# A change to a kernel

A Trainium2 kernel in raw Bass. Each change is traced through the code before it is run; then its result is given, and at the end why.

## The inputs

From the reference program:

~~~python
D_MODEL = 1024
BATCH = 1
SEQ = 256
DEPTH = 2
N_MIXERS = 2
MIX_WIDTH = 2 * D_MODEL
EPS = 1e-6
MEM_LEN = 256
MEM_HEADS = 4
MEM_WIDTH = MIX_WIDTH // 4
MEM_HEAD_DIM = MEM_WIDTH // MEM_HEADS
SSD_HEAD_DIM = 64
SSD_INNER = MIX_WIDTH - MEM_WIDTH
SSD_HEADS = SSD_INNER // SSD_HEAD_DIM
SSD_GROUPS = 4
SSD_HEADS_PER_GROUP = SSD_HEADS // SSD_GROUPS
SSD_STATE = 128
SSD_CONV = 4
SSD_CHUNK = 128
SSD_CONV_DIM = SSD_INNER + 2 * SSD_GROUPS * SSD_STATE
SSD_IN = SSD_INNER + SSD_CONV_DIM + SSD_HEADS + MEM_WIDTH
SB_HEAD_DIM = 128
SB_WIDTH = MIX_WIDTH - MEM_WIDTH
SB_HEADS = SB_WIDTH // SB_HEAD_DIM
SB_BLOCK = 128
SB_IN = 3 * SB_WIDTH + MEM_WIDTH
FFN_HIDDEN = ((-(-8 * D_MODEL // 3) + 255) // 256) * 256
N_SSD_LAYERS = (DEPTH + 1) // 2
N_SB_LAYERS = DEPTH // 2
kernel_name = "hybrid_ssd_stickbreak_memxattn_trunk"
~~~

The reference program's inputs, by name, type and shape:

~~~text
x: float32 [1, 256, 1024]
mem: float32 [1, 256, 1024]
mix_norm_g: float32 [2, 1024]
ffn_norm_g: float32 [2, 1024]
mem_norm_g: float32 [1024]
mem_w_kv: float32 [2, 1024, 1024]
mem_q_norm_g: float32 [2, 128]
mem_k_norm_g: float32 [2, 128]
ssd_w_in: float32 [1, 1024, 4632]
ssd_conv_w: float32 [1, 4, 2560]
ssd_conv_b: float32 [1, 2560]
ssd_dt_bias: float32 [1, 24]
ssd_a_log: float32 [1, 24]
ssd_d: float32 [1, 24]
ssd_norm_g: float32 [1, 1536]
ssd_w_out: float32 [1, 2048, 1024]
sb_w_in: float32 [1, 1024, 5120]
sb_q_norm_g: float32 [1, 128]
sb_k_norm_g: float32 [1, 128]
sb_w_out: float32 [1, 2048, 1024]
ffn_w_gate_up: float32 [2, 1024, 5632]
ffn_w_down: float32 [2, 2816, 1024]
~~~

## The kernel

This version passes the check below. Parts that the changes do not touch are left out, as marked.

~~~python
from contextlib import ExitStack
import concourse.bass as bass
from concourse import mybir
P = 128
SEQ, D, MEM = 256, 1024, 256
TOK = SEQ // P
KT = D // P
MIX = 2 * D
MEM_W = MIX // 4
MEM_HEADS = 4
INNER = MIX - MEM_W
GROUPS, STATE, HP = 4, 128, 64
HEADS = INNER // HP
HPG = HEADS // GROUPS
GW = INNER // GROUPS
CONV = 4
CONV_DIM = INNER + 2 * GROUPS * STATE
SB_HEADS = INNER // P
FFN = ((-(-8 * D // 3) + 255) // 256) * 256
EPS = 1e-6
FT = CONV_DIM // P
MT = MIX // P
HT = FFN // P
SCALE = float(P) ** -0.5
RING = 4
COLS = 512
UNIT_KT = 4
QM0 = INNER + CONV_DIM
DTQ = (HEADS + MEM_W) // 2
XB = INNER
# ... lines 31 to 37 left out
FFN_BLOCKS = FFN // 256
OUT0_ROWS = [12, 14, 0, 2, 4, 6, 8, 10]
OUT1_ROWS = [0, 2, 4, 6, 8, 10, 12, 14]
DOWN_ROWS = list(range(0, HT, 2))
# ... lines 42 to 49 left out
UNITS = U_DOWN1 + len(DOWN_ROWS)
U_SEG = 17
# ... lines 52 to 59 left out
PLAN = {u: [] for u in range(-1, UNITS)}
def _plan():
    def at(u, *steps):
        PLAN[u] += steps
    def block_end(name):
        names = [n for n, _, _ in IN0]
        if name in names:
            return U_IN0 + 2 * names.index(name) + 1
        return U_IN1 + 2 * [n for n, _, _ in IN1].index(name) + 1
    def input_transposes(u, p):
        at(u, *[("xT", p, t, h) for t in range(TOK) for h in range(2)])
# ... lines 71 to 95 left out
    at(17, ("xsn", 2, 0), ("xsn", 2, 1))
    at(17, ("hT", "km0", 0), ("hT", "km0", 1))
    gc = [(g, c) for g in range(GROUPS) for c in range(TOK)]
    for i in range(len(gc) + 2):
        if 1 <= i <= len(gc):
            at(U_SEG + i, ("seg", *gc[i - 1]))
        if i >= 2:
            g, c = gc[i - 2]
            at(U_SEG + i, ("yd", g, c))
            at(U_SEG + i, ("yo", g) if c else ("st", g))
    at(21, ("hT", "km1", 0), ("hT", "km1", 1))
    def memory_attention(l, u_scores, u_p0, u_o0, u_p1, u_o1):
        for u, (hp, t) in zip(u_scores, [(0, 0), (0, 1), (1, 0), (1, 1)]):
            at(u, ("sc", l, hp, t))
        at(u_p0, ("pT", l, 0), ("pT", l, 1))
        at(u_o0, ("mo", l, 0))
        at(u_p1, ("pT", l, 2), ("pT", l, 3))
        at(u_o1, ("mo", l, 1))
    at(26, ("gate", 0))
    memory_attention(0, (22, 23, 24, 25), 26, 27, 27, 27)
    at(27, ("gate", 1))
    at(28, *[("yT", j) for j in range(3)])
    at(29, *[("yT", j) for j in range(3, 6)])
    input_transposes(U_FFN0 - 1, 1)
    for l, u in ((0, U_FFN0), (1, U_FFN1)):
        for j in range(FFN_BLOCKS):
            at(u + 2 * j + 2, ("ffnT", l, j))
    input_transposes(U_IN1 - 1, 2)
    for n in ("qm1", "k0", "k1", "k2", "q0", "q1", "q2"):
        at(block_end(n) + 2, ("hT", n, 0), ("hT", n, 1))
    u = block_end("v0") + 1
    late = []
    for p in range(SB_HEADS // 2):
        a, b = 2 * p, 2 * p + 1
        at(u, ("z", a), ("z", b))
        at(u + 1, ("C", a), ("C", b))
        late += [(u + 2, ("O", a), ("O", b))]
        u += 2
    for step in late:
        at(*step)
    e = block_end("q2")
    memory_attention(1, (e, e, e + 2, e + 2), e + 4, e + 6, e + 7, e + 8)
    input_transposes(U_FFN1 - 1, 3)
_plan()
NO_BANK = ("gate", "silu", "seg")
USES = {s: i for i, s in enumerate(s for u in sorted(PLAN) for s in PLAN[u] if s[0] not in NO_BANK)}
NAT = {"qm0": ("hT", "qm0", 1), "B": ("xb", 0, 1), "C": ("xb", 1, 1), "xs0": ("xb", 2, 1),
       "xs1": ("xb", 3, 1), "xs2": ("xb", 4, 1), "km0": ("hT", "km0", 1), "km1": ("hT", "km1", 1)}
NAT.update({n: ("hT", n, 1) for n in ("qm1", "k0", "k1", "k2", "q0", "q1", "q2")})
NAT_ORDER = list(NAT)
HEAD_NORMS = [n for n in NAT_ORDER if n[0] in "kq"]
CONV_TILES = [12, 16, 0, 4, 8]
def trunk(nc, x, mem, mix_norm_g, ffn_norm_g, mem_norm_g, mem_w_kv, mem_q_norm_g, mem_k_norm_g,
          ssd_w_in, ssd_conv_w, ssd_conv_b, ssd_dt_bias, ssd_a_log, ssd_d, ssd_norm_g, ssd_w_out,
          sb_w_in, sb_q_norm_g, sb_k_norm_g, sb_w_out, ffn_w_gate_up, ffn_w_down, out):
    F, R, I32 = mybir.dt.float32, mybir.dt.float32r, mybir.dt.int32
    ACT, ALU, AX = mybir.ActivationFunctionType, mybir.AluOpType, mybir.AxisListType
    ctx = ExitStack()
    with ctx:
        def sb(name, shape, dt=F):
            return ctx.enter_context(nc.sbuf_tensor(name, shape, dt))
        def under(specs):
            guards = [nc.sbuf_tensor(*s) for s in specs]
            made = [g.__enter__() for g in guards]
            for g in reversed(guards):
                g.__exit__(None, None, None)
            return made
        UW = UNIT_KT * COLS
# ... lines 164 to 168 left out
        xr = sb("xr", [P, TOK, D])
# ... lines 170 to 176 left out
        ones = sb("ones", [P, P])
        ROWS_A, ROWS_B = 80 + 20 + 8, 16 + 12 + 6
        vrow = sb("vrow", [P, 3, P])
# ... lines 180 to 184 left out
        def cols(n):
            taken[0] += n
            return small[:, taken[0] - n:taken[0]]
        bias_b, alog_b, d_b = cols(HEADS), cols(HEADS), cols(HEADS)
# ... lines 189 to 203 left out
        bcT, xsT, bn, gm, xpad, xdte, seg = under(
            [("bcT", [P, 8, SEQ], F), ("xsT", [P, 4, SEQ], F), ("bn", [P, 4, P], F),
             ("gm", [P, GROUPS, 2, P], F), ("xpad", [P, 2, HPG, P], F), ("xdte", [P, GW], F),
             ("seg", [P, 2, HPG, P], F)])
        oT_hi0 = sb("oT_hi0", [P, MT, SEQ], R)
        oT_lo0 = sb("oT_lo0", [P, MT, SEQ], R)
# ... lines 210 to 218 left out
        memn = zs[:, :, 0:D]
# ... lines 220 to 224 left out
        def qmT(l, h):
            return qmT0[:, h:h + 2, :] if l == 0 else hg[h // 2][:].rearrange("p (a b) t -> p a (b t)", a=2)
        acc = [[ctx.enter_context(nc.psum_tensor(f"acc{i}{j}", [P, COLS], F)) for j in range(2)]
               for i in range(2)]
        bank = [ctx.enter_context(nc.psum_tensor(f"bank{i}", [P, COLS], F)) for i in range(4)]
        cs_rows = nc.dram_tensor("cs_rows", (TOK * GROUPS, HPG * P), F, kind="Internal").ap()
        sems = {}
        def S(name):
            if name not in sems:
                sems[name] = ctx.enter_context(nc.semaphore(name))
            return sems[name]
# ... lines 236 to 240 left out
        bank_read = [S(f"bank_read{i}") for i in range(4)]
        def col_unit(w, c0, width, half):
            rows = w[half * UNIT_KT * P:(half + 1) * UNIT_KT * P, c0:c0 + width]
            return rows.rearrange("(t p) n -> p t n", p=P)
        def gate_up_unit(l, j, half):
            return [col_unit(ffn_w_gate_up[l], g * FFN + j * 256, 256, half) for g in range(2)]
        def row_unit(w, kt):
            return w[kt * P:(kt + 2) * P, :].rearrange("(t p) n -> p t n", p=P)
        SRC = []
# ... lines 250 to 259 left out
        LANDED = []
        for u, (src, _) in enumerate(SRC):
            LANDED.append((LANDED[u - RING] if u >= RING else 0) + 16 * (2 if isinstance(src, list) else 1))
        ENDS = {}
        for i, (name, _, width) in enumerate(IN0):
            ENDS[U_IN0 + 2 * i + 1] = ("block", A_IN0 + i, name, width)
        for i, (name, _, width) in enumerate(IN1):
# ... lines 267 to 277 left out
        def wait_acc(eng, u, j, rows_j=None):
            kind, a = ENDS[u][:2]
            if j == (3 if kind == "rows" else 1):
                eng.wait_ge(unit_used, u + 1)
            else:
                eng.wait_ge(acc_done, done_before[a] + j + 1)
        ROWS_AT = [A_OUT0, A_DOWN0, A_OUT1, A_DOWN1]
        MODE = {}
# ... lines 286 to 294 left out
        def wait_acc_read(eng, a, j):
            eng.wait_ge(acc_free[a % 2], col_free[a] - TOK + j + 1)
        def T(step):
            return bank[USES[step] % 4]
        def wait_full(eng, step):
            eng.wait_ge(bank_full[USES[step] % 4], USES[step] // 4 + 1)
        def wait_read(eng, step):
            eng.wait_ge(bank_read[USES[step] % 4], USES[step] // 4 + 1)
        def filled(step, ins):
            ins.then_inc(bank_full[USES[step] % 4], 1)
        def read(step, ins):
            ins.then_inc(bank_read[USES[step] % 4], 1)
        BLOCK_ACC = {n: A_IN0 + i for i, (n, _, _) in enumerate(IN0)}
        BLOCK_ACC.update({n: A_IN1 + i for i, (n, _, _) in enumerate(IN1)})
        def natb(name):
            return nat[NAT_ORDER.index(name) % 2]
        def each(ap, n):
            return ap.unsqueeze(2).broadcast_to([P, ap.shape[1], n])
        def whole(ap, k):
            return ap.unsqueeze(1).broadcast_to([P, k, ap.shape[1]])
        def heads_of(c, g, n=HPG, first=0):
            at = c * HEADS + g * HPG + first
            return slice(at, at + n)
        def conv_w(j, ft):
            return vcol[:, j * FT + ft:j * FT + ft + 1]
        def conv_b(ft):
            return vcol[:, 80 + ft:81 + ft]
        MIX_G = ROWS_A + ROWS_B
        XT_GAIN = [MIX_G, ROWS_A, MIX_G + KT, ROWS_A + KT, 100]
        NORM_G = ROWS_A + 16
        MQ, MK, SQ_, SK_ = ROWS_A + 28, ROWS_A + 30, ROWS_A + 32, ROWS_A + 33
        def xt_index(step):
            if step[0] == "memT":
                return 4 + 2 * step[1] + step[2]
            _, p, t, h = step
            return (0 if p == 0 else 4 + 4 * p) + 2 * t + h
        SC_ORDER = [(l, hp, t) for l in range(2) for hp in range(2) for t in range(TOK)]
        block = ctx.enter_context(nc.Block())
        @block.sync
        def _(sp):
            def small_loads():
                rows = [(0, 0, ssd_conv_w[0].rearrange("j (f p) -> (j f) p", p=P)),
                        (0, 80, ssd_conv_b[0].rearrange("(f p) -> f p", p=P)),
                        (0, 100, mem_norm_g.rearrange("(f p) -> f p", p=P)),
                        (1, 0, ffn_norm_g.rearrange("l (f p) -> (l f) p", p=P)),
                        (1, 16, ssd_norm_g[0].rearrange("(f p) -> f p", p=P)),
                        (1, 28, mem_q_norm_g), (1, 30, mem_k_norm_g), (1, 32, sb_q_norm_g), (1, 33, sb_k_norm_g)]
                for b, r, v in rows:
                    sp.dma_start(vrow[r:r + v.shape[0], b, :], v).then_inc(S("vectors_landed"), 16)
                for dst, v in ((bias_b, ssd_dt_bias), (alog_b, ssd_a_log), (d_b, ssd_d)):
                    sp.dma_start(dst, v.broadcast_to([P, HEADS])).then_inc(S("head_vectors_landed"), 16)
                for t in range(TOK):
                    sp.dma_start(memn[:, t, :], mem[0, t * P:(t + 1) * P, :]).then_inc(S("mem_landed"), 16)
            def cs_out():
                wait_read(sp, ("csT",))
                sp.dma_start(cs_rows.rearrange("k (h t) -> (k h) t", h=HPG),
                             vrow[0:TOK * HEADS, 2, :]).then_inc(S("cs_rows_written"), 16)
            def decays_in(i):
                g, c = i // TOK, i % TOK
                sp.wait_ge(S("cs_rows_written"), 16)
                if i >= 2:
                    wait_full(sp, ("yd", g - 1, c))
                k = c * GROUPS + g
                sp.dma_start(seg[:, i % 2].rearrange("p h t -> p (h t)"),
                             cs_rows[k:k + 1, :].broadcast_to([P, HPG * P])).then_inc(S(f"decays_landed{i % 2}"), 16)
            for u in range(UNITS):
                if u == 2:
                    sp.wait_ge(S("x_landed0"), 16)
                if u == RING:
                    small_loads()
                src, n = SRC[u]
                if u >= RING:
                    sp.wait_ge(unit_used, u - RING + 1)
                srcs = src if isinstance(src, list) else [src]
                dst = raw[u % RING][:, 0:n].rearrange("p (t g n) -> p t g n", t=srcs[0].shape[1], g=len(srcs))
                for g, part in enumerate(srcs):
                    sp.dma_start(dst[:, :, g, :], part).then_inc(raw_landed[u % RING], 16)
                if u == 4 + RING:
                    cs_out()
                if U_SEG <= u - RING < U_SEG + TOK * GROUPS:
                    decays_in(u - RING - U_SEG)
        @block.gpsimd
        def _(pool):
            made = [0]
            def link(ins):
                made[0] += 1
                ins.then_inc(S("pool_seq"), 1)
                pool.wait_ge(S("pool_seq"), made[0])
            link(nc.gpsimd.memset(ones[:], 1.0))
            for m, op, cm, step in ((ident, ALU.is_equal, 1, -1), (tle, ALU.is_ge, -1, 1),
                                    (tlt, ALU.is_gt, -1, 1), (tgt, ALU.is_gt, 1, -1)):
                nc.gpsimd.affine_select(out=m[:], in_=ones[:], compare_op=op, fill=0.0, base=0,
                                        pattern=[[step, P]], channel_multiplier=cm).then_inc(S("masks"), 1)
            nc.gpsimd.memset(xpad[:].rearrange("p c h n -> p (c h n)"), 0.0).then_inc(S("xpad_clear"), 1)
            pool.wait_ge(S("xpad_clear"), 1)
            def scan_inputs(g, c):
                if g == 0 and c == 0:
                    for j in range(3):
                        for t in range(TOK):
                            wait_read(pool, ("xsn", j, t))
                    pool.wait_ge(S("dtdte"), 1)
                if g:
                    wait_full(pool, ("yd", g - 1, c))
                xg = y[:, c, g * GW:(g + 1) * GW].rearrange("p (j e n) -> p j e n", e=2, n=HP)
                xp = xpad[:, c].rearrange("p (j e) n -> p j e n", e=2)
                dg = dt[:, heads_of(c, g)].rearrange("p (j e) -> p j e", e=2)
                for e in range(2):
                    last = nc.gpsimd.tensor_tensor(xp[:, :, e, e * HP:(e + 1) * HP], xg[:, :, e, :],
                                                   each(dg[:, :, e], HP), ALU.mult)
                last.then_inc(S("xpad"), 1)
                if c == 0:
                    if g:
                        wait_full(pool, ("st", g - 1))
                    nc.gpsimd.tensor_tensor(xdte[:].rearrange("p (h n) -> p h n", n=HP),
                                            y[:, 0, g * GW:(g + 1) * GW].rearrange("p (h n) -> p h n", n=HP),
                                            each(dte[:, heads_of(0, g)], HP), ALU.mult).then_inc(S("xdte"), 1)
                pool.wait_ge(S("xpad"), 2 * g + c + 1)
                pool.wait_ge(S("xdte"), g + 1)
                yg = y[:, c, g * GW:(g + 1) * GW].rearrange("p (h n) -> p h n", n=HP)
                nc.gpsimd.tensor_tensor(yg, yg, each(d_b[:, heads_of(0, g)], HP), ALU.mult).then_inc(S("skip"), 1)
            def diag_mask(buf, s):
                v = buf[:, s].rearrange("p (b t) -> p b t", t=P)[:, 0:3:2, :]
                return nc.gpsimd.tensor_tensor(v, v, whole(tlt[:], 2), ALU.mult)
            for u in range(-1, UNITS):
                for step in PLAN[u]:
                    kind = step[0]
                    if kind == "seg":
                        scan_inputs(step[1], step[2])
                    elif kind == "yo":
                        g = step[1]
                        wait_read(pool, ("yd", g, 1))
                        wait_read(pool, step)
                        yg = y[:, 1, g * GW:(g + 1) * GW]
                        nc.gpsimd.tensor_tensor(yg, yg, yoff[:], ALU.add).then_inc(S("y_whole"), 1)
                    elif kind == "z":
                        wait_read(pool, step)
                        diag_mask(spb, step[1] % 2).then_inc(S("sp_masked"), 1)
                    elif kind == "C":
                        pool.wait_ge(S("w_exp"), step[1] + 1)
                        diag_mask(lsb, step[1] % 4).then_inc(S("w_masked"), 1)
        @block.scalar
        def _(act):
            made = [0]
            def link(ins):
                made[0] += 1
                ins.then_inc(S("act_seq"), 1)
                act.wait_ge(S("act_seq"), made[0])
            def f(out_, in_, func=ACT.Copy, **k):
                return nc.scalar.activation(out_, in_, func, **k)
            act.dma_start(vrow[0:16, 2, :], mix_norm_g.rearrange("l (f p) -> (l f) p", p=P)).then_inc(S("gain_landed"), 16)
            for t in range(TOK):
                act.dma_start(xr[:, t, :], x[0, t * P:(t + 1) * P, :]).then_inc(S(f"x_landed{t}"), 16)
            act.preload_act_table_set("natural_log_exp_and_others")
            split_at = [0]
            def split_to(u):
                while split_at[0] < min(u, UNITS):
                    v = split_at[0]
                    n = SRC[v][1]
                    act.wait_ge(raw_landed[v % RING], LANDED[v])
                    f(hi[v % RING][:, 0:n], raw[v % RING][:, 0:n]).then_inc(hi_ready, 1)
                    split_at[0] += 1
            ssq_sums = [0]
            def sum_squares(p, src):
                i = ssq_sums[0]
                for t in range(TOK):
                    f(sq[:], src[:, t, :], ACT.Square, accum_out=ssq_x[:, t:t + 1]).then_inc(S("x_ssq"), 1)
                    act.wait_ge(S("x_ssq"), TOK * i + t + 1)
                ssq_sums[0] += 1
# ... lines 463 to 499 left out
            def dt_scan():
                act.wait_ge(S("dt_biased"), 1)
                link(f(dta, dtv, ACT.Abs))
                link(f(dta, dta, ACT.Exp, scale=-1.0))
                f(dta, dta, ACT.Ln, bias=1.0).then_inc(S("dt_log"), 1)
                act.wait_ge(S("head_vectors_landed"), 48)
                f(alog_b, alog_b, ACT.Exp).then_inc(S("dt_log"), 1)
            def step_xT(step):
                i = xt_index(step)
                mem_ = step[0] == "memT"
                t, h = step[-2:]
                dst = (mT_hi if mem_ else aT_hi)[:, 4 * h:4 * h + 4, t * P:(t + 1) * P]
                act.wait_ge(S("hg"), i + 1)
                f(dst, hg[i % 2][:]).then_inc(S("aT_hi"), 1)
            def conv_first(i, h):
                step, n = ("xb", i, h), 2 * i + h
                ft = CONV_TILES[i] + 2 * h
                wait_full(act, step)
                if n >= 2:
                    act.wait_ge(S("conv_silu"), n - 1)
                for q in range(2):
                    last = f(conv[n % 2][:, q, :], T(step)[:, q * SEQ:(q + 1) * SEQ], ACT.Identity,
                             scale=conv_w(3, ft + q), bias=conv_b(ft + q))
                last.then_inc(S("conv_first"), 1)
            def conv_silu(i, h):
                wait_read(act, ("xb", i, h))
                if i >= 3 and h == 0:
                    wait_full(act, ("xsn", i - 3, 1))
                dst = bcT[:, 4 * i + 2 * h:4 * i + 2 * h + 2, :] if i < 2 else xsT[:, 2 * h:2 * h + 2, :]
                f(dst, conv[h][:], ACT.Silu).then_inc(S("conv_silu"), 1)
            def steps(step):
                kind = step[0]
                if kind in ("xT", "memT"):
                    step_xT(step)
                elif kind == "cs":
                    wait_read(act, step)
                    f(dte, dte, ACT.Exp).then_inc(S("cs_exp"), 1)
                    f(ecs, cs[:, HEADS:2 * HEADS], ACT.Exp).then_inc(S("cs_exp"), 1)
                elif kind == "hT":
                    _, name, h = step
# ... lines 540 to 567 left out
                elif kind == "st":
                    g = step[1]
                    wait_full(act, step)
                    if g:
                        wait_full(act, ("yo", g - 1))
                    read(step, f(state[:], T(step)[:, 0:GW]))
                elif kind == "gate":
                    half = step[1]
                    s = slice(0, 2 * COLS) if half == 0 else slice(2 * COLS, INNER)
                    for t in range(TOK):
                        f(zs[:, t, s], zs[:, t, s], ACT.Silu).then_inc(S("z_silu"), 1)
                    for g in (2 * half, 2 * half + 1):
                        act.wait_ge(S("gated"), g + 1)
                        for t in range(TOK):
                            at = 4 * half + 2 * t + g % 2
                            f(sq[:, 0:GW], y[:, t, g * GW:(g + 1) * GW], ACT.Square,
                              accum_out=ssqy[:, at:at + 1]).then_inc(S("y_ssq"), 1)
                            act.wait_ge(S("y_ssq"), TOK * g + t + 1)
                elif kind == "yT":
# ... lines 587 to 603 left out
                elif kind == "pT":
                    _, l, h = step
                    wait_full(act, step)
                    if h >= 2:
                        wait_full(act, ("mo", l, 0))
                    read(step, f(pmT[l][:, h % 2].rearrange("p m t -> p (m t)"), T(step)[:]))
                elif kind == "mo":
# ... lines 611 to 636 left out
                    f(b, b, ACT.Exp).then_inc(S("w_exp"), 1)
                elif kind == "O":
                    wait_full(act, step)
                    f(oT_hi1[:, step[1], :], T(step)[:, 0:SEQ]).then_inc(S("O_hi"), 1)
            for u in range(-1, UNITS):
                if ("xT", 0, 0, 0) in PLAN[u] or u in ENDS and ENDS[u][0] == "rows":
                    if u == UNITS - 1:
                        break
                    for t in range(TOK):
                        split_to(u + 2 + t)
                        for step in PLAN[u]:
                            if step[0] == "xT" and step[2] == t:
                                steps(step)
                    split_to(u + 4)
                    if u == -1:
                        for t in range(TOK):
                            act.wait_ge(S(f"x_landed{t}"), 16)
                        sum_squares(0, xr)
                    else:
                        i = ENDS[u][2]
                        act.wait_ge(S("x_added"), 4 * (i + 1))
                        sum_squares(i + 1, xr)
                    if u in (U_FFN0 - 1, U_FFN1 - 1):
                        act.preload_act_table_set("silu_and_others")
                    continue
                split_to(u + 3)
                if u in ENDS:
                    kind, a = ENDS[u][:2]
                    if kind == "block":
                        end_block(u, a, *ENDS[u][2:])
                        if ENDS[u][2] == "dtq0":
                            dt_scan()
                    elif kind == "ffn":
                        l, j = ENDS[u][2:]
                        if j == 0:
                            act.wait_ge(S("rstd"), 3 + 2 * l)
                        for t in range(TOK):
                            wait_acc(act, u, t)
                            f(sg[:, j % 2, t, :], acc[a % 2][t][:, 0:256], ACT.Silu,
                              scale=rstd_x[2 * l + 1][:, t:t + 1]).then_inc(S("gate_silu"), 1)
                for step in PLAN[u]:
                    steps(step)
                if u == 3:
                    act.wait_ge(S("mem_landed"), 32)
                    sum_squares(4, memn)
            for t in range(TOK):
                for h in range(2):
                    act.wait_ge(S("x_added"), 13 + 2 * t + h)
                    c = slice(h * COLS, (h + 1) * COLS)
                    act.dma_start(out[0, t * P:(t + 1) * P, c], xr[:, t, c]).then_inc(S("out_written"), 16)
            act.wait_ge(S("out_written"), 64)
        @block.vector
        def _(dve):
            made = [0]
            def link(ins):
                made[0] += 1
                ins.then_inc(S("dve_seq"), 1)
                dve.wait_ge(S("dve_seq"), made[0])
            v = nc.vector
            split_at = [0]
            def split_to(u):
                while split_at[0] < min(u, UNITS):
                    w = split_at[0]
                    n = SRC[w][1]
                    dve.wait_ge(hi_ready, w + 1)
                    v.tensor_tensor(lo[w % RING][:, 0:n], raw[w % RING][:, 0:n],
                                    hi[w % RING][:, 0:n].bitcast(F), ALU.subtract).then_inc(lo_ready, 1)
                    split_at[0] += 1
            def rsqrt(dst, ssq, n, count, done, nth):
                a, h, t = v8[:, 0:n], h8[:, 0:n], t8[:, 0:n]
                link(v.tensor_scalar(a, ssq, 1.0 / count, EPS, ALU.mult, ALU.add))
# ... lines 708 to 718 left out
            def row_norm(p, i):
                dve.wait_ge(S("x_ssq"), TOK * i)
                rsqrt(rstd_x[p], ssq_x, 2, D, S("rstd"), i)
            def input_tile(first):
                halves = [first[:-1] + (h,) for h in range(2)]
                mem_, t = first[0] == "memT", first[-2]
                for h, step in enumerate(halves):
                    g0 = XT_GAIN[4 if mem_ else step[1]] + 4 * h
                    wait_full(dve, step)
                    v.tensor_tensor(hg[h][:], T(step)[:].rearrange("p (k t) -> p k t", k=4),
                                    each(vcol[:, g0:g0 + 4], P), ALU.mult).then_inc(S("hg"), 1)
                for h, step in enumerate(halves):
                    sl = (slice(None), slice(4 * h, 4 * h + 4), slice(t * P, (t + 1) * P))
                    dve.wait_ge(S("aT_hi"), xt_index(step) + 1)
                    read(step, v.tensor_tensor((mT_lo if mem_ else aT_lo)[sl], hg[h][:],
                                               (mT_hi if mem_ else aT_hi)[sl].bitcast(F), ALU.subtract))
            def steps(step):
                kind = step[0]
                if kind == "par" and step[1] == 0:
# ... lines 738 to 748 left out
                elif kind == "cs":
# ... lines 750 to 752 left out
                    dve.wait_ge(S("cs_exp"), 2)
                    v.tensor_tensor(dte, dte, dt[:, 0:HEADS], ALU.mult).then_inc(S("dtdte"), 1)
                elif kind == "xb":
                    _, i, h = step
# ... lines 757 to 804 left out
                elif kind == "gate":
                    half = step[1]
                    dve.wait_ge(S("z_silu"), TOK * (half + 1))
                    dve.wait_ge(S("y_whole"), 2 * half + 2)
                    for g in (2 * half, 2 * half + 1):
                        s = slice(g * GW, (g + 1) * GW)
                        v.tensor_tensor(y[:, :, s], y[:, :, s], zs[:, :, s], ALU.mult).then_inc(S("gated"), 1)
                    dve.wait_ge(S("y_ssq"), TOK * 2 * (half + 1))
                    ryh = ry[:, 4 * half:4 * half + 4]
                    rsqrt(ryh, ssqy[:, 4 * half:4 * half + 4], 4, GW, S("y_rstd"), half + 1)
# ... lines 815 to 838 left out
                elif kind == "mo":
                    _, l, hp = step
                    dve.wait_ge(S("mo_hi"), 2 * l + hp + 1)
                    s = slice(12 + 2 * hp, 14 + 2 * hp)
                    read(step, v.tensor_tensor(oT_lo[l][:, s, :].rearrange("p h t -> p (h t)"), T(step)[:],
# ... lines 844 to 871 left out
            def head_norm(name):
                i = HEAD_NORMS.index(name)
                dve.wait_ge(S("squares"), i + 1)
                link(v.reduce_sum(ssq8, sq[:].rearrange("p (h n) -> p h n", n=P), axis=AX.X))
                rsqrt(r8, ssq8, 8, P, S("head_rstd"), i + 1)
                b = natb(name)[:].rearrange("p t (h n) -> p (t h) n", n=P)
                v.tensor_tensor(b, b, each(r8, P), ALU.mult).then_inc(S("nat_normed"), 1)
            for u in range(-1, UNITS):
                rows = u in ENDS and ENDS[u][0] == "rows"
                if u == -1 or rows:
                    if u == -1:
                        steps(("par", 0))
                    i = ENDS[u][2] + 1 if rows else 0
                    split_to(u + 2)
                    for t in range(TOK):
                        for h in range(2 if rows else 0):
                            wait_acc(dve, u, 2 * t + h)
                            xs_ = xr[:, t, h * COLS:(h + 1) * COLS]
                            v.tensor_tensor(xs_, acc[(ENDS[u][1] + t) % 2][h][:], xs_,
                                            ALU.add).then_inc(S("x_added"), 1)
                        split_to(u + 2 + t)
                        if u < UNITS - 1:
                            input_tile(("xT", i, t, 0))
                    if u < UNITS - 1:
                        split_to(u + 4)
                        row_norm(i, i + 2 if i else 1)
                    continue
                split_to(u + 3)
                if u in ENDS:
                    kind, a = ENDS[u][:2]
                    name = ENDS[u][2]
                    if kind == "block" and name == "dtq0":
                        dve.wait_ge(S("head_vectors_landed"), 48)
                        for t in range(TOK):
                            wait_acc_read(dve, a, t)
                        b2 = dtv.rearrange("p (t h) -> p t h", t=TOK)
                        v.tensor_tensor(b2, b2, whole(bias_b, TOK), ALU.add).then_inc(S("dt_biased"), 1)
                        dve.wait_ge(S("dt_log"), 2)
                        link(v.scalar_tensor_tensor(dt, dtv, 0.0, dta, ALU.max, ALU.add))
                        v.scalar_tensor_tensor(da.rearrange("p (t h) -> p t h", t=TOK),
                                               dt.rearrange("p (t h) -> p t h", t=TOK), -1.0,
                                               whole(alog_b, TOK), ALU.mult, ALU.mult).then_inc(S("da"), 1)
                    elif kind == "block" and (name in HEAD_NORMS or name == "dtq1"):
                        head_norm("qm0" if name == "dtq1" else name)
                    elif kind == "ffn":
                        l, j = ENDS[u][2:]
                        n = FFN_BLOCKS * l + j
                        if j >= 2:
                            wait_full(dve, ("ffnT", l, j - 2))
                        for t in range(TOK):
                            dve.wait_ge(S("gate_silu"), TOK * n + t + 1)
                            v.scalar_tensor_tensor(un[:, j % 2, t, :], acc[a % 2][t][:, 256:512],
                                                   rstd_x[2 * l + 1][:, t:t + 1], sg[:, j % 2, t, :],
                                                   ALU.mult, ALU.mult).then_inc(acc_free[a % 2], 1)
                for step in PLAN[u]:
                    steps(step)
                if u == 3:
                    row_norm(4, 2)
        @block.tensor
        def _(pe):
            mm = nc.tensor.matmul
            def begin(step):
                i = USES[step]
                if i >= 4:
                    pe.wait_ge(bank_read[i % 4], i // 4)
                return bank[i % 4]
            def tr(dst, src):
                return nc.tensor.transpose(dst, src, ident[:])
            def products(ps, stat_hi, stat_lo, mov_hi, mov_lo, first, last):
                mm(ps, stat_hi, mov_lo, start=first, stop=False)
                mm(ps, stat_hi, mov_hi, start=False, stop=False)
                return mm(ps, stat_lo, mov_hi, start=False, stop=last)
            def wait_acc_free(a, j):
                b = a - 2
                if b < 0:
                    return
                if b in MODE:
                    _, i, t = MODE[b]
                    pe.wait_ge(S("x_added"), 4 * i + 2 * t + j + 1)
                else:
                    wait_acc_read(pe, b, j)
            def col_products(u, a, half, t, width, act_hi, act_lo):
                s = u % RING
                pe.wait_ge(lo_ready, u + 1)
                if half == 0:
                    wait_acc_free(a, t)
                for k in range(UNIT_KT):
                    kt = half * UNIT_KT + k
                    tt, w = slice(t * P, (t + 1) * P), slice(k * width, (k + 1) * width)
                    last = products(acc[a % 2][t][:, 0:width], act_hi[:, kt, tt], act_lo[:, kt, tt],
                                    hi[s][:, w], lo[s][:, w], kt == 0, kt == KT - 1)
                return last
# ... lines 964 to 976 left out
            def steps(step):
# ... lines 978 to 981 left out
                if kind == "par" and step[1] == 0:
                    pe.wait_ge(S("gain_landed"), 16)
                    pe.wait_ge(S("masks"), 4)
                    last = nc.tensor.transpose(b[:, 0:16], vrow[0:16, 2, :], ident[0:16, 0:16])
                elif kind == "par":
                    pe.wait_ge(S("vectors_landed"), 144)
                    pe.wait_ge(S("masks"), 4)
                    nc.tensor.transpose(b[:, 0:ROWS_A], vrow[0:ROWS_A, 0, :], ident[0:ROWS_A, 0:ROWS_A])
                    last = nc.tensor.transpose(b[:, P:P + ROWS_B], vrow[0:ROWS_B, 1, :], ident[0:ROWS_B, 0:ROWS_B])
                elif kind == "xT":
                    _, p, t, h = step
                    if p == 0:
                        pe.wait_ge(S(f"x_landed{t}"), 16)
                    else:
                        pe.wait_ge(S("x_added"), 4 * (p - 1) + 2 * t + h + 1)
                    for k in range(4):
                        last = tr(b[:, k * P:(k + 1) * P], xr[:, t, (4 * h + k) * P:(4 * h + k + 1) * P])
                elif kind == "memT":
                    _, t, h = step
                    pe.wait_ge(S("mem_landed"), 32)
                    for k in range(4):
                        last = tr(b[:, k * P:(k + 1) * P], memn[:, t, (4 * h + k) * P:(4 * h + k + 1) * P])
                elif kind == "cs":
                    pe.wait_ge(S("da"), 1)
# ... lines 1006 to 1017 left out
                elif kind == "xb":
                    _, i, h = step
                    name = ["B", "C", "xs0", "xs1", "xs2"][i]
                    wait_acc_read_all(BLOCK_ACC[name])
                    for q in range(2):
                        for t in range(TOK):
# ... lines 1024 to 1067 left out
                elif kind == "sc":
                    _, l, hp, t = step
                    for h in range(2):
                        wait_read(pe, ("hT", f"km{l}", h))
                        wait_read(pe, ("hT", f"qm{l}", h))
                    for h in range(2):
                        hh = 2 * hp + h
# ... lines 1075 to 1083 left out
                elif kind == "mo":
                    _, l, hp = step
                    wait_acc_read_all(BLOCK_ACC[f"vm{l}"])
                    for h in range(2):
                        wait_read(pe, ("pT", l, 2 * hp + h))
                    for h in range(2):
                        c0 = (2 * hp + h) * P
# ... lines 1091 to 1099 left out
                elif kind == "z":
                    h = step[1]
                    for n in ("k", "q"):
                        wait_read(pe, ("hT", f"{n}{h // 4}", h % 4 // 2))
                    mm(b[:, 0:SEQ], kT[:, h, 0:P], qT[:, h, :], start=True, stop=True)
                    last = mm(b[:, SEQ:SEQ + P], kT[:, h, P:SEQ], qT[:, h, P:SEQ], start=True, stop=True)
# ... lines 1106 to 1112 left out
                elif kind == "O":
# ... lines 1114 to 1116 left out
                    if h % 4 == 0:
                        wait_acc_read_all(BLOCK_ACC[f"v{h // 4}"])
                    mm(b[:, 0:SEQ], vn[:, 0, h * P:(h + 1) * P], w[:, 0:SEQ], start=True, stop=False)
                    last = mm(b[:, P:SEQ], vn[:, 1, h * P:(h + 1) * P], w[:, SEQ:SEQ + P], start=False, stop=True)
                filled(step, last)
            def wait_acc_read_all(a):
                for t in range(TOK):
                    wait_acc_read(pe, a, t)
            def inputs_ready(p, t):
                for h in range(2):
                    wait_read(pe, ("memT", t, h) if p == 4 else ("xT", p, t, h))
            def column_phase(u0, a0, p, widths, memory=()):
                for i, width in enumerate(widths):
                    u, a = u0 + 2 * i, a0 + i
                    operand = (mT_hi, mT_lo) if i in memory else (aT_hi, aT_lo)
                    if i == 0:
                        inputs_ready(p, 0)
                        col_products(u, a, 0, 0, width, *operand)
                        for h in range(2):
                            steps(("xT", p, 1, h))
                        col_products(u + 1, a, 1, 0, width, *operand).then_inc(acc_done, 1)
                        inputs_ready(p, 1)
                        col_products(u, a, 0, 1, width, *operand).then_inc(unit_used, 1)
                        for step in PLAN[u]:
                            steps(step)
                        col_products(u + 1, a, 1, 1, width, *operand).then_inc(unit_used, 1)
                        for step in PLAN[u + 1]:
                            steps(step)
                        continue
                    if memory and i == min(memory):
                        for t in range(TOK):
                            inputs_ready(4, t)
                    for half in range(2):
                        last = col_products(u + half, a, half, 0, width, *operand)
                        if half == 1:
                            last.then_inc(acc_done, 1)
                        col_products(u + half, a, half, 1, width, *operand).then_inc(unit_used, 1)
                        for step in PLAN[u + half]:
                            steps(step)
            def row_phase(u0, a0, p, rows, needs, act_hi, act_lo):
                def part(i, t):
                    return row_products(u0 + i, a0, rows[i], t, i == 0, i == len(rows) - 1, act_hi, act_lo)
                n = len(rows)
                for i in range(n - 2):
                    for step in needs(rows[i]):
                        wait_read(pe, step)
                    part(i, 0)
                    part(i, 1).then_inc(unit_used, 1)
                    for step in PLAN[u0 + i]:
                        steps(step)
                for i in (n - 2, n - 1):
                    for step in needs(rows[i]):
                        wait_read(pe, step)
                    part(i, 0)
                part(n - 2, 1).then_inc(unit_used, 1)
                for h in range(2 if p else 0):
                    steps(("xT", p, 0, h))
                part(n - 1, 1).then_inc(unit_used, 1)
            for step in PLAN[-1]:
                if step[:1] + step[2:3] != ("xT", 1):
                    steps(step)
            column_phase(U_IN0, A_IN0, 0, [b[2] for b in IN0], [i for i, b in enumerate(IN0) if b[0][1:2] == "m"])
            row_phase(U_OUT0, A_OUT0, 1, OUT0_ROWS,
                      lambda kt: [("mo", 0, (kt - 12) // 2)] if kt >= 12 else [("yT", kt // 2)], oT_hi0, oT_lo0)
            column_phase(U_FFN0, A_FFN0, 1, [COLS] * FFN_BLOCKS)
            row_phase(U_DOWN0, A_DOWN0, 2, DOWN_ROWS, lambda kt: [("ffnT", 0, kt // 2)], uT_hi, uT_lo)
            column_phase(U_IN1, A_IN1, 2, [b[2] for b in IN1])
            row_phase(U_OUT1, A_OUT1, 3, OUT1_ROWS,
                      lambda kt: [("mo", 1, (kt - 12) // 2)] if kt >= 12 else [("O", kt), ("O", kt + 1)],
                      oT_hi1, oT_lo1)
            column_phase(U_FFN1, A_FFN1, 3, [COLS] * FFN_BLOCKS)
            row_phase(U_DOWN1, A_DOWN1, None, DOWN_ROWS, lambda kt: [("ffnT", 1, kt // 2)], uT_hi, uT_lo)
_INS = ["x", "mem", "mix_norm_g", "ffn_norm_g", "mem_norm_g", "mem_w_kv", "mem_q_norm_g", "mem_k_norm_g",
        "ssd_w_in", "ssd_conv_w", "ssd_conv_b", "ssd_dt_bias", "ssd_a_log", "ssd_d", "ssd_norm_g", "ssd_w_out",
        "sb_w_in", "sb_q_norm_g", "sb_k_norm_g", "sb_w_out", "ffn_w_gate_up", "ffn_w_down"]
def kernel(**inputs):
# ... lines 1193 to 1197 left out
    for name in _INS:
        a = np.ascontiguousarray(inputs[name])
        arrays[f"in_{name}"] = a
        args.append(nc.dram_tensor(f"in_{name}", a.shape, mybir.dt.from_np(a.dtype), kind="ExternalInput").ap())
    out = nc.dram_tensor("out", (1, SEQ, D), mybir.dt.float32, kind="ExternalOutput").ap()
# ... lines 1203 to 1205 left out
~~~

## The check

Each version is built for the chip and then run in the instruction-level simulator with its race detector on. The run must end, and the outputs must be finite and agree with the reference within bounds. A version can fail by a data race, a semaphore race, a deadlock, NaN or inf, wrong values, a read of memory that it has not written, or a refusal by the build. The simulator fills memory that was never written with NaN and refuses most reads of bytes that still belong to an earlier tile. The race detector takes semaphore waits and drains, with what follows from them, as order. Queue order serves between TensorE's matmuls and transposes, except in the row-tile case below; on another engine it does not order a compute instruction's write after an earlier compute instruction's read, whatever the distance. It also counts as data races, when nothing orders them, two engines on one PSUM bank and 32-partition quadrant, reads included; two matmuls from different row tiles of one tiling mode into one bank and quadrant; and two Pool instructions in which different Q7 cores both read or both write the same 16 partitions, the cores being counted from each operand's start partition. A wait on an engine's compute instruction covers its earlier compute instructions. Most reads of SBUF or PSUM bytes last written under another tensor's name are refused, padding included.

## Change 1, to the kernel above

~~~diff
--- before.py
+++ after.py
@@ -103,19 +103,19 @@
             g, c = gc[i - 2]
             at(U_SEG + i, ("yd", g, c))
             at(U_SEG + i, ("yo", g) if c else ("st", g))
-    at(21, ("hT", "km1", 0), ("hT", "km1", 1))
-    def memory_attention(l, u_scores, u_p0, u_o0, u_p1, u_o1):
+    def memory_attention(l, u_scores, u_p, u_o):
         for u, (hp, t) in zip(u_scores, [(0, 0), (0, 1), (1, 0), (1, 1)]):
             at(u, ("sc", l, hp, t))
-        at(u_p0, ("pT", l, 0), ("pT", l, 1))
-        at(u_o0, ("mo", l, 0))
-        at(u_p1, ("pT", l, 2), ("pT", l, 3))
-        at(u_o1, ("mo", l, 1))
+        for hp in range(2):
+            at(u_p[2 * hp], ("pT", l, 2 * hp))
+            at(u_p[2 * hp + 1], ("pT", l, 2 * hp + 1))
+            at(u_o[hp], ("mo", l, hp))
+    memory_attention(0, (21, 22, 23, 24), (23, 24, 25, 26), (25, 27))
     at(26, ("gate", 0))
-    memory_attention(0, (22, 23, 24, 25), 26, 27, 27, 27)
     at(27, ("gate", 1))
     at(28, *[("yT", j) for j in range(3)])
     at(29, *[("yT", j) for j in range(3, 6)])
+    at(30, ("hT", "km1", 0), ("hT", "km1", 1))
     input_transposes(U_FFN0 - 1, 1)
     for l, u in ((0, U_FFN0), (1, U_FFN1)):
         for j in range(FFN_BLOCKS):
@@ -134,10 +134,11 @@
     for step in late:
         at(*step)
     e = block_end("q2")
-    memory_attention(1, (e, e, e + 2, e + 2), e + 4, e + 6, e + 7, e + 8)
+    memory_attention(1, (e, e, e + 2, e + 2), (e + 4, e + 4, e + 7, e + 7), (e + 6, e + 8))
     input_transposes(U_FFN1 - 1, 3)
 _plan()
 NO_BANK = ("gate", "silu", "seg")
+EARLY = ("seg",)
 USES = {s: i for i, s in enumerate(s for u in sorted(PLAN) for s in PLAN[u] if s[0] not in NO_BANK)}
 NAT = {"qm0": ("hT", "qm0", 1), "B": ("xb", 0, 1), "C": ("xb", 1, 1), "xs0": ("xb", 2, 1),
        "xs1": ("xb", 3, 1), "xs2": ("xb", 4, 1), "km0": ("hT", "km0", 1), "km1": ("hT", "km1", 1)}
@@ -332,19 +333,10 @@
         block = ctx.enter_context(nc.Block())
         @block.sync
         def _(sp):
-            def small_loads():
-                rows = [(0, 0, ssd_conv_w[0].rearrange("j (f p) -> (j f) p", p=P)),
-                        (0, 80, ssd_conv_b[0].rearrange("(f p) -> f p", p=P)),
-                        (0, 100, mem_norm_g.rearrange("(f p) -> f p", p=P)),
-                        (1, 0, ffn_norm_g.rearrange("l (f p) -> (l f) p", p=P)),
-                        (1, 16, ssd_norm_g[0].rearrange("(f p) -> f p", p=P)),
-                        (1, 28, mem_q_norm_g), (1, 30, mem_k_norm_g), (1, 32, sb_q_norm_g), (1, 33, sb_k_norm_g)]
-                for b, r, v in rows:
-                    sp.dma_start(vrow[r:r + v.shape[0], b, :], v).then_inc(S("vectors_landed"), 16)
-                for dst, v in ((bias_b, ssd_dt_bias), (alog_b, ssd_a_log), (d_b, ssd_d)):
-                    sp.dma_start(dst, v.broadcast_to([P, HEADS])).then_inc(S("head_vectors_landed"), 16)
-                for t in range(TOK):
-                    sp.dma_start(memn[:, t, :], mem[0, t * P:(t + 1) * P, :]).then_inc(S("mem_landed"), 16)
+            def x_in(t):
+                for h in range(2):
+                    c = slice(h * COLS, (h + 1) * COLS)
+                    sp.dma_start(xr[:, t, c], x[0, t * P:(t + 1) * P, c]).then_inc(S(f"x_landed{t}{h}"), 16)
             def cs_out():
                 wait_read(sp, ("csT",))
                 sp.dma_start(cs_rows.rearrange("k (h t) -> (k h) t", h=HPG),
@@ -358,10 +350,11 @@
                 sp.dma_start(seg[:, i % 2].rearrange("p h t -> p (h t)"),
                              cs_rows[k:k + 1, :].broadcast_to([P, HPG * P])).then_inc(S(f"decays_landed{i % 2}"), 16)
             for u in range(UNITS):
-                if u == 2:
-                    sp.wait_ge(S("x_landed0"), 16)
+                if u in (0, 2):
+                    x_in(u // 2)
                 if u == RING:
-                    small_loads()
+                    for t in range(TOK):
+                        sp.dma_start(memn[:, t, :], mem[0, t * P:(t + 1) * P, :]).then_inc(S("mem_landed"), 16)
                 src, n = SRC[u]
                 if u >= RING:
                     sp.wait_ge(unit_used, u - RING + 1)
@@ -375,16 +368,22 @@
                     decays_in(u - RING - U_SEG)
         @block.gpsimd
         def _(pool):
-            made = [0]
-            def link(ins):
-                made[0] += 1
-                ins.then_inc(S("pool_seq"), 1)
-                pool.wait_ge(S("pool_seq"), made[0])
-            link(nc.gpsimd.memset(ones[:], 1.0))
+            nc.gpsimd.memset(ones[:], 1.0).then_inc(S("ones_made"), 1)
+            pool.wait_ge(S("ones_made"), 1)
             for m, op, cm, step in ((ident, ALU.is_equal, 1, -1), (tle, ALU.is_ge, -1, 1),
                                     (tlt, ALU.is_gt, -1, 1), (tgt, ALU.is_gt, 1, -1)):
                 nc.gpsimd.affine_select(out=m[:], in_=ones[:], compare_op=op, fill=0.0, base=0,
                                         pattern=[[step, P]], channel_multiplier=cm).then_inc(S("masks"), 1)
+            rows = [(0, 0, ssd_conv_w[0].rearrange("j (f p) -> (j f) p", p=P)),
+                    (0, 80, ssd_conv_b[0].rearrange("(f p) -> f p", p=P)),
+                    (0, 100, mem_norm_g.rearrange("(f p) -> f p", p=P)),
+                    (1, 0, ffn_norm_g.rearrange("l (f p) -> (l f) p", p=P)),
+                    (1, 16, ssd_norm_g[0].rearrange("(f p) -> f p", p=P)),
+                    (1, 28, mem_q_norm_g), (1, 30, mem_k_norm_g), (1, 32, sb_q_norm_g), (1, 33, sb_k_norm_g)]
+            for b, r, v in rows:
+                pool.dma_start(vrow[r:r + v.shape[0], b, :], v).then_inc(S("vectors_landed"), 16)
+            for dst, v in ((bias_b, ssd_dt_bias), (alog_b, ssd_a_log), (d_b, ssd_d)):
+                pool.dma_start(dst, v.broadcast_to([P, HEADS])).then_inc(S("head_vectors_landed"), 16)
             nc.gpsimd.memset(xpad[:].rearrange("p c h n -> p (c h n)"), 0.0).then_inc(S("xpad_clear"), 1)
             pool.wait_ge(S("xpad_clear"), 1)
             def scan_inputs(g, c):
@@ -442,8 +441,6 @@
             def f(out_, in_, func=ACT.Copy, **k):
                 return nc.scalar.activation(out_, in_, func, **k)
             act.dma_start(vrow[0:16, 2, :], mix_norm_g.rearrange("l (f p) -> (l f) p", p=P)).then_inc(S("gain_landed"), 16)
-            for t in range(TOK):
-                act.dma_start(xr[:, t, :], x[0, t * P:(t + 1) * P, :]).then_inc(S(f"x_landed{t}"), 16)
             act.preload_act_table_set("natural_log_exp_and_others")
             split_at = [0]
             def split_to(u):
@@ -650,7 +647,8 @@
                     split_to(u + 4)
                     if u == -1:
                         for t in range(TOK):
-                            act.wait_ge(S(f"x_landed{t}"), 16)
+                            for h in range(2):
+                                act.wait_ge(S(f"x_landed{t}{h}"), 16)
                         sum_squares(0, xr)
                     else:
                         i = ENDS[u][2]
@@ -660,6 +658,9 @@
                         act.preload_act_table_set("silu_and_others")
                     continue
                 split_to(u + 3)
+                for step in PLAN[u]:
+                    if step[0] in EARLY:
+                        steps(step)
                 if u in ENDS:
                     kind, a = ENDS[u][:2]
                     if kind == "block":
@@ -675,7 +676,8 @@
                             f(sg[:, j % 2, t, :], acc[a % 2][t][:, 0:256], ACT.Silu,
                               scale=rstd_x[2 * l + 1][:, t:t + 1]).then_inc(S("gate_silu"), 1)
                 for step in PLAN[u]:
-                    steps(step)
+                    if step[0] not in EARLY:
+                        steps(step)
                 if u == 3:
                     act.wait_ge(S("mem_landed"), 32)
                     sum_squares(4, memn)
@@ -897,6 +899,9 @@
                         row_norm(i, i + 2 if i else 1)
                     continue
                 split_to(u + 3)
+                for step in PLAN[u]:
+                    if step[0] in EARLY:
+                        steps(step)
                 if u in ENDS:
                     kind, a = ENDS[u][:2]
                     name = ENDS[u][2]
@@ -924,7 +929,8 @@
                                                    rstd_x[2 * l + 1][:, t:t + 1], sg[:, j % 2, t, :],
                                                    ALU.mult, ALU.mult).then_inc(acc_free[a % 2], 1)
                 for step in PLAN[u]:
-                    steps(step)
+                    if step[0] not in EARLY:
+                        steps(step)
                 if u == 3:
                     row_norm(4, 2)
         @block.tensor
@@ -991,7 +997,7 @@
                 elif kind == "xT":
                     _, p, t, h = step
                     if p == 0:
-                        pe.wait_ge(S(f"x_landed{t}"), 16)
+                        pe.wait_ge(S(f"x_landed{t}{h}"), 16)
                     else:
                         pe.wait_ge(S("x_added"), 4 * (p - 1) + 2 * t + h + 1)
                     for k in range(4):
@@ -1172,9 +1178,15 @@
                 for h in range(2 if p else 0):
                     steps(("xT", p, 0, h))
                 part(n - 1, 1).then_inc(unit_used, 1)
+            def keep_warm(n):
+                for _ in range(n):
+                    mm(bank[3][:, 0:P], ones[:], ones[:], start=True, stop=True)
+            pe.wait_ge(S("ones_made"), 1)
+            keep_warm(12)
             for step in PLAN[-1]:
                 if step[:1] + step[2:3] != ("xT", 1):
                     steps(step)
+            keep_warm(10)
             column_phase(U_IN0, A_IN0, 0, [b[2] for b in IN0], [i for i, b in enumerate(IN0) if b[0][1:2] == "m"])
             row_phase(U_OUT0, A_OUT0, 1, OUT0_ROWS,
                       lambda kt: [("mo", 0, (kt - 12) // 2)] if kt >= 12 else [("yT", kt // 2)], oT_hi0, oT_lo0)
~~~

### Trace

1. Hunks in order.
- Plan: `hT km1` moves from unit 21 to 30. Layer 0 `sc` moves to 21..24, `pT` to 23, 24, 25, 26, and `mo` to 25 and 27. Layer 1 keeps its units. `USES`, and so the banks, shift.
- `EARLY = ("seg",)` is new.
- Sync: `x_in` loads `xr` in halves on `x_landed{t}{h}`, `small_loads` goes, and the `mem` loads stay at `u == RING`.
- Pool: `link` goes and `ones_made` comes in. The loads of `vrow`, `bias_b`, `alog_b` and `d_b` now issue from Pool.
- Scalar: the x loads go, and four x waits replace two.
- Scalar and Vector: `seg` steps run before the block end.
- Tensor: `xT` waits on its own half, and `keep_warm` writes `bank[3][:, 0:P]`.

2. x loads. `x_in(0)` issues at u=0 and `x_in(1)` at u=2. Does each reader wait on its own bytes? `xT` with p=0 reads `xr[:, t, (4*h+k)*P...]`, which for h=1 is columns 512..1023, the half written by `c = slice(h*COLS, (h+1)*COLS)`. It waits on `x_landed{t}{h}` at 16, with one DMA per semaphore. Scalar's Square pass waits on all four. The removed `sp.wait_ge(S("x_landed0"), 16)` only paced the queue, since raw slots 2 and 3 are fresh at u=2 and 3.

3. Small loads on Pool. There are nine `vrow` DMAs, 9*16 = 144, which matches `vectors_landed` 144. Three more give 48, which matches `head_vectors_landed` 48. The dtype does not change, and plain copies from GpSimd are allowed. Pool itself reads `d_b` in `scan_inputs` behind `dtdte`. That increment comes from Vector after its `head_vectors_landed` 48 wait, so the read is covered. Pool's `link` had one use, now `ones_made`.

4. `keep_warm`. Is `bank[3]` live? The start of `_plan` is left out. If `PLAN[-1]` is `par 0` and the four `xT` steps, their uses are 0,1,2,3,4. The Tensor prologue skips t=1, so banks 0,1,2 are filled and bank 3 is first used by `xT 0 1 0`, later on the same queue. Operands are fp32 SBUF, the output is 128 fp32 columns in one bank, and `ones` is waited on. TensorE writes to `bank[3]` keep their order, all on full row tiles, and nothing reads the dummy product.

5. `hT km1` at 30. Widths suggest fourteen first-phase blocks (the table is left out), hence units 0..27, with the output phase at 28..35. `row_phase` runs `PLAN` for its first six units, 28..33, so 30 is issued. `km1` has index 7 in `NAT_ORDER`, nat slot 1. The next user of that slot is `k0`, index 9, in the second input phase. The only printed consumer is `sc` with l=1, which is later.

6. `seg` early. The seg bodies on Scalar and Vector are left out. `seg` index k runs at unit 18+k and reuses slot k%2 after `yd` index k-2, which Tensor issues at unit 17+k, one unit before. Both engines move the step alike, so no printed cycle appears.

7. Attention order. Does `mo 0 0` still follow its inputs? Unit 25 has `seg`, `yd 3 0`, `st 3`, `mo 0 0`, `pT 2`. `pT 0` and `pT 1` are at 23 and 24, after `sc 0 1` at 22. `pT 2` reuses `pmT` slot 0 and waits for `mo 0` to be full, which comes earlier in the plan. `mo` needs block `vm0`; its position is left out, though the counts leave room before 25.

8. Destination of `mo`. It writes `oT_hi` and `oT_lo`, slices `12 + 2*hp` to `14 + 2*hp`. `under(...)` allocates tensors, releases them, and `oT_hi0` and `oT_lo0` are made next, over the same bytes. Offsets per partition, with HPG = 6 and GW = 384:
- `bcT` 0..8191
- `xsT` 8192..12287
- `bn` 12288..14335
- `gm` 14336..18431
- `xpad` 18432..24575
- `xdte` 24576..26111
- `seg` 26112..32255, so slot 0 is 26112..29183 and slot 1 is 29184..32255
- `oT_hi0` 0..16383 and `oT_lo0` 16384..32767

9. `mo 0 0` touches slices 12 and 13. The hi part is 12288..14335, which is `bn`. The lo part is 16384+12288 = 28672..30719, the end of seg slot 0 and the first 1536 bytes (three heads) of seg slot 1. Is `seg` dead by then?

10. The scan loop runs i = 0..9. `seg` gc[i-1] is at 17+i: first at 18, last `(3,1)` at 25. `yd` gc[i-2] is at 17+i: first `(0,0)` at 19, a middle trip i=5 gives `(1,1)` at 22, and the last, i=9, gives `(3,1)` at unit 26. Slot use follows `seg[:, i % 2]` with i = 2g+c, so `(3,1)` sits in slot 1. `decays_in` holds a refill until `wait_full(sp, ("yd", g - 1, c))`, so `yd` is the reader of that slot. The last `yd` therefore reads slot 1 at unit 26, after `mo 0 0` at unit 25. Before the change `mo 0 0` stood at 27, behind that `yd` on Tensor.

11. Does any wait hold the Vector write back? Vector's `mo` waits on `mo_hi`, produced by Scalar from the filled bank. That covers Tensor work up to `mo 0 0`, namely `yd 3 0` and `st 3`, so slot 0 and `bn` are finished. It does not cover `yd 3 1`.

12. Does any wait order Tensor's `yd 3 1` against that write? In `USES`, `mo 0 0` is n, `pT 2` is n+1 and `yd 3 1` is n+2. Its `begin` waits for the read of use n-2, which is `yd 3 0`. Unit 26 products wait `lo_ready` 27, which `split_to(27)` at Vector's unit 24 already gives, and on block accumulators read at unit 23. Step 7's `pT 2` adds no Tensor wait on the `mo` read. The write to `oT_lo0` and the read of `seg` slot 1 are unordered.

13. The rest. `mo 0 1` at 27 covers the first half of `gm` and the end of `seg`, and follows `yd 3 1` on Tensor, so it closes. `gate` after `pT 3` at 26 touches `zs`, `y` and `sq` only.

14. The fault is the overlay. Vector's low half of `mo 0 0` lands in seg slot 1 with no semaphore between it and the last `yd`. Had the write been ordered before the read, the read would meet bytes written under `oT_lo0`; since nothing orders the pair, the race detector should name it as a data race. A refusal for another tensor's bytes is the nearest alternative. The left-out `yd` operands are the remaining doubt, small given the `decays_in` guard. The version is expected to fail with a data race.

Verdict before the run: it fails with a data race (chance of passing: 5 in 100).

### Result

The version failed with a data race.

~~~text
RaceCondition: Single-core race (core 0)
WRITE(oT_lo0) without proper synchronization with prior op READ(seg) which is PE instruction #874, but this WRITE is only synchronized with PE instructions through #845.
Prior Instruction I-4096 :  PE Matmult wait:S[xpad]>=8 out=[dt.float32@bank1_set:[[512, 128], [1, 128]]] in=[dt.float32@xpad_set+768:[[1536, 128], [1, 128]], dt.float32@seg_set+768:[[1536, 128], [1, 128]]] start_tensor_calc=True stop_tensor_calc=False tile_size=(128, 128) tile_position=(0, 0) 
Current Instruction I-2011 : DVE TensorTensor wait:S[mo_hi]>=1 out=[dt.float32r@oT_lo0_set+3072:[[4096, 128], [1, 512]]] in=[dt.float32@bank3_set:[[512, 128], [1, 512]], dt.float32@oT_hi0_set+3072:[[4096, 128], [1, 512]]] op=AluOpType.subtract  update:S[bank_read3]++1
~~~

## Trying a fix

Steps 9 to 12 found this: PE #874 is `yd 3 1` at unit 26 (`xpad>=8`) reading `seg` slot 1; DVE I-2011 is the low half of `mo 0 0`, covered only through #845. `mo 0 0` must follow `yd 3 1`; `pT 2` moves behind it, sparing Scalar a forward wait.

~~~diff
--- before.py
+++ after.py
@@ -111,5 +111,5 @@
             at(u_p[2 * hp + 1], ("pT", l, 2 * hp + 1))
             at(u_o[hp], ("mo", l, hp))
-    memory_attention(0, (21, 22, 23, 24), (23, 24, 25, 26), (25, 27))
+    memory_attention(0, (21, 22, 23, 24), (23, 24, 26, 26), (26, 27))
     at(26, ("gate", 0))
     at(27, ("gate", 1))
~~~

The scan steps enter unit 26 first, so Tensor issues `yd 3 1`, `yo 3`, `mo 0 0`, `pT 2`, `pT 3`. The `mo_hi` wait then covers the last `seg` read. Banks shift, but `mo 0 0` and `pT 2` need only the reads of `yd 3 0` and `st 3`, both from unit 25. The remaining risk is a fault after this point that the race hid, such as `hT km1` at unit 30, whose operands are left out. Chance of passing: 77 in 100.

The patched version failed with a data race.

~~~text
RaceCondition: Single-core race (core 0)
READ(zs) without proper synchronization with prior op WRITE(zs) which is Activation instruction #153, but this READ is only synchronized with Activation instructions through #151.
Prior Instruction I-853 : ACT Activation wait:S[acc_done]>=14 out=[dt.float32@zs_set+1024:[[3072, 128], [1, 512]]] in=[dt.float32@acc10_set:[[512, 128], [1, 512]], 0, dt.float32@small_set+362:[[480, 128], [1, 1]], 0] func=ActivationFunctionType.Copy  update:S[acc_free1]++1
Current Instruction I-858 : ACT Activation out=[dt.float32@zs_set+1024:[[3072, 128], [1, 512]]] in=[dt.float32@zs_set+1024:[[3072, 128], [1, 512]], 0, 1, 0] func=ActivationFunctionType.Silu  update:S[z_silu]++1
~~~

### A second try, on top of the first

The first fault is gone: the race of `oT_lo0` with `seg` no longer shows, and one it hid does. The prior write, Activation #153, waits `acc_done` 14, so it ends the fourteenth block, accumulator 13, at unit 27. It copies `acc10` into `zs` from column 1024. The current read is the first Silu of `("gate", 1)`, also at unit 27, covered only through #151. Before change 1, `pT 3` stood at 27: its read by Scalar came after the block end, Tensor's `mo 0 1` waited for it, and Scalar's wait on that bank covered the write. Change 1 moved `pT 3` to 26, before the block end, so the chain is lost. Scalar queue order does not serve. The gate now waits for both copies through `acc_free`, which stays right wherever `pT` is placed.

~~~diff
--- before.py
+++ after.py
@@ -572,4 +572,7 @@
                     half = step[1]
                     s = slice(0, 2 * COLS) if half == 0 else slice(2 * COLS, INNER)
+                    if half == 1:
+                        for t in range(TOK):
+                            wait_acc_read(act, A_IN0 + len(IN0) - 1, t)
                     for t in range(TOK):
                         f(zs[:, t, s], zs[:, t, s], ACT.Silu).then_inc(S("z_silu"), 1)
~~~

The block end at unit 27 precedes the gate on Scalar, and each copy increments `acc_free1`, so the new waits can be met and cover both halves of `zs`. No bank, tile or increment is added. `gate 0` at unit 26 already passed in the run. The doubt is later: `hT km1` at unit 30, the `yT` steps and other orders that rested on the old placement have not yet been checked. Chance of passing: 77 in 100.

The patched version passed the check.

The patched version passed and was not run on a chip. The runs confirm both faults. The patch cures them; no run tested moving `pT 2` alone. `mo 0 0` and `pT 2` each lose a unit of the earlier placing. "need only the reads" holds for the waits on the banks alone: `mo 0 0` also waits for `pT 0`, `pT 1` and block `vm0`, and the Tensor lines of `pT 2` are left out. Scalar's wait in `mo`, in the lost chain, is a guess at left-out lines. `pT 3` back at 27 would likely serve too.

## Why change 1 failed

For the first fault the rule is the check's: a wait on a compute instruction covers that engine's earlier compute instructions, and the `yd 3 1` read came later than the `mo 0 0` matmuls. Before the change the plan put those matmuls at unit 27, behind the read. With that order restored the same wait covers it, since the Trainium skill's TensorE page has matmuls complete in program order.

The second fault is a read after a write on one engine. The skill's VectorE page says that without a semaphore such a read can be stale, and gives a ScalarE case as well. A wait on a count that the write itself raises supplies the order.

A chip would be exposed to the first fault too. The skill's architecture overview calls unsynchronised access by two engines a real hazard; wrong data on a chip was not run.

The trace in hindsight. The forecast was right. Steps 8 to 12 decided it: the byte ranges, units 25 against 26, and the missing wait hold. The banks fit as well, since `mo 0 0` in bank 3 puts `yd 3 1`, two uses later, in bank 1.

Step 13 is false in "touches `zs`, `y` and `sq` only": `gate` also writes `ssqy` through `accum_out` and `ry` through `rsqrt`. It also looked only at the gate at 26 and missed `("gate", 1)` at 27, which lost its order with the block end when `pT 3` moved to 26. The first race hid this, and the verdict is unchanged.

Step 4 guessed the contents of `PLAN[-1]`. Steps 5 and 7 rested on the left-out block table, step 6 on left-out `seg` bodies, step 11 on unprinted readers of `bn`, and step 12 on unprinted Tensor lines of `pT`. The first message settles that `yd 3 1` reads `seg` slot 1 and that no wait covers it. The pass of the patched version shows no fault in the move of `hT km1` to unit 30.

To carry over. When a plan step moves earlier and its output overlays scratch tensors, compute the byte range it writes and check that waits or drains order the write after the last use of those bytes on every engine, the writing one included. A wait on a compute instruction covers that instruction, the earlier compute instructions of its engine and what they waited for, but no later one. Check also which later steps took their order from the old place of the moved step, even between instructions of one engine.
